# A change to a kernel

A Trainium2 kernel in raw Bass. Each change is traced through the code before it is run; then its result is given, and at the end why.

## The inputs

From the reference program:

~~~python
D_MODEL = 2048
BATCH = 1
SEQ = 256
DEPTH = 1
F32 = jnp.float32
CHUNK = 64
N_META = 16
N_MIXERS = 3
CONV_WIDTH = 31
MLA_HEADS = D_MODEL // 128
MLA_Q_LORA = D_MODEL // 4
MLA_KV_LORA = D_MODEL // 8
MLA_NOPE = 128
MLA_ROPE = 64
MLA_V = 128
ROPE_THETA = 10000.0
Q_BLOCK = 128
HGRN_HEAD_DIM = 128
HGRN_HEADS = D_MODEL // HGRN_HEAD_DIM
HGRN_BLOCK = 16
N_EXPERTS = 32
N_GROUPS = 4
EXPERTS_PER_GROUP = N_EXPERTS // N_GROUPS
TOP_K = 2
EXPERT_FF = D_MODEL // 4
MOE_BLOCK = 256
DEEPNORM_ALPHA = (2 * DEPTH) ** 0.25
DEEPNORM_BETA = (8 * DEPTH) ** -0.25
N_CONV_LAYERS = len(range(0, DEPTH, N_MIXERS))
N_MLA_LAYERS = len(range(1, DEPTH, N_MIXERS))
N_HGRN_LAYERS = len(range(2, DEPTH, N_MIXERS))
LN_EPS = 1e-5
RMS_EPS = 1e-6
kernel_name = 'hybrid_chunk_causal_conv_mla_hgrn2_moe'
~~~

The reference program's inputs, by name, type and shape:

~~~text
x: float32 [1, 256, 2048]
meta_tokens: float32 [16, 2048]
ln_mix_g: float32 [1, 2048]
ln_mix_b: float32 [1, 2048]
ln_ffn_g: float32 [1, 2048]
ln_ffn_b: float32 [1, 2048]
conv_pw1_w: float32 [1, 2048, 4096]
conv_pw1_b: float32 [1, 4096]
conv_dw_w: float32 [1, 31, 2048]
conv_dw_b: float32 [1, 2048]
conv_ln_g: float32 [1, 2048]
conv_ln_b: float32 [1, 2048]
conv_pw2_w: float32 [1, 2048, 2048]
conv_pw2_b: float32 [1, 2048]
mla_wdq: float32 [0, 2048, 512]
mla_q_norm_g: float32 [0, 512]
mla_wuq: float32 [0, 512, 3072]
mla_wdkv: float32 [0, 2048, 320]
mla_kv_norm_g: float32 [0, 256]
mla_wukv: float32 [0, 256, 4096]
mla_wo: float32 [0, 2048, 2048]
hgrn_w_in: float32 [0, 2048, 8192]
hgrn_lb_logits: float32 [1, 2048]
hgrn_norm_g: float32 [0, 128]
hgrn_wo: float32 [0, 2048, 2048]
router_w: float32 [2048, 32]
router_b: float32 [32]
moe_w_gate: float32 [1, 32, 2048, 512]
moe_w_up: float32 [1, 32, 2048, 512]
moe_w_down: float32 [1, 32, 512, 2048]
~~~

## The kernel

This version passes the check below. Parts that the changes do not touch are left out, as marked.

~~~python
import concourse.bass as bass
from concourse import mybir
from concourse.bass import ds
from contextlib import ExitStack
D = 2048
SEQ = 256
META = 16
LEN = META + SEQ
TAPS = 31
E = 32
GROUPS = 4
PER = E // GROUPS
FF = 512
P = 128
KT = D // P
TT = SEQ // P
SLOTS = 64
# ... lines 18 to 21 left out
PAR = 5 + TAPS
RING = 12
# ... lines 24 to 27 left out
QUAD = 4
QUADS = E // QUAD
# ... lines 30 to 39 left out
TERMS = 17
# ... lines 41 to 46 left out
def build(nc, xT_in, x_in, par_in, w1, w2, b2, ln1_g, ln1_b, ln2_g, ln2_b, rw_in, rb_in, wg, wu, wd, out):
    f32, bf16, u32, i32 = mybir.dt.float32, mybir.dt.bfloat16, mybir.dt.uint32, mybir.dt.int32
    f32r = mybir.dt.float32r
    ALU, ACT, AX = mybir.AluOpType, mybir.ActivationFunctionType, mybir.AxisListType
    ctx = ExitStack()
    with ctx:
        def sb(name, shape, dt=f32):
            return ctx.enter_context(nc.sbuf_tensor(name, shape, dt))
        def sem(name):
            return ctx.enter_context(nc.semaphore(name))
        def under(name, shape):
            with nc.sbuf_tensor(name, shape, f32r) as tensor:
                return tensor
# ... lines 60 to 62 left out
        ring_xT = sb("ring", [P, RING * 2048 + KT * LEN])
# ... lines 64 to 69 left out
        s_lo = under("s_lo", [P, KT, SEQ])
        conv = sb("conv", [P, KT, SEQ])
        x_hi = under("x_hi", [P, KT, LEN])
        h = sb("h", [P, TT, D])
        gain_bias_r = under("gain_bias_r", [P, 2, D])
        b2_rows = gain_bias_r[0:2, 1, :]
        ln_parts = gain_bias_r[:, 0, 0:4 * KT].rearrange("p (w a k) -> p w a k", w=2, a=2)
        h_lo_all = sb("h_lo_all", [P, 2, D])
# ... lines 78 to 103 stand in the diff
        stats = sb("stats", [P, TT, 4, 6])
# ... lines 105 to 110 stand in the diff
        grank = sb("grank", [P, GROUPS])
        sel_in = sb("sel_in", [P, TT, E])
        best = sb("best", [P, TT, 8])
# ... lines 114 to 120 left out
        weight = sb("weight", [P, TT, E])
        expert_no = sb("expert_no", [P, E])
        most = sb("most", [P, 1])
        more = sb("more", [P, BLOCKS])
        quads_f = sb("quads_f", [P, 5])
# ... lines 126 to 144 stand in the diff
        def running(j):
            bank = 7 - j % 2
            return ps[:, bank, 0:SEQ], ps[:, bank, SEQ:2 * SEQ]
        def products_of(j):
            return terms[:, SUMMED * (j % 2):SUMMED * (j % 2) + SUMMED, :]
# ... lines 150 to 159 left out
        ps_end = ps[:, 4:6, :]
        ps_gain = ps[:, 0:3, :]
        SCALED_BANK = (6, 7, 3, 4)
# ... lines 163 to 168 stand in the diff
        first_used = sem("first_used")
        freed = [sem(f"freed{s}") for s in range(RING)]
        xT_in_s = [sem(f"xT{q}") for q in range(PIECES[0])]
# ... lines 172 to 182 left out
        s_hi_s, s_lo_s = sem("s_hi_s"), sem("s_lo_s")
        glu_s = sem("glu_s")
# ... lines 185 to 190 stand in the diff
        kept = sem("kept")
        ones_r_s = sem("ones_r_s")
# ... lines 193 to 209 left out
        rows_ps = sem("rows_ps")
# ... lines 211 to 224 left out
        weighted = sem("weighted")
# ... lines 226 to 229 left out
        add_ps = sem("add_ps")
        added = sem("added")
        act_done = sem("act_done")
# ... lines 233 to 241 stand in the diff
        gain2_s, bias2_s = sem("gain2_in"), sem("bias2_in")
        out_dve, out_pool = sem("out_dve"), sem("out_pool")
        out_s = sem("out_s")
        block = ctx.enter_context(nc.Block())
        def wait(eng, s, value):
            if isinstance(value, int) and value <= 0:
                return
            eng.wait_ge(s, value)
# ... lines 250 to 281 left out
        def chunk_used(eng, s, items):
            if not (isinstance(items, int) and items <= 0):
                eng.wait_ge(freed[s], items)
        def last_use(kind, s):
            return s // 4 * 4 + 3 if kind != "down" else s + 1
        def n_is(n, value):
            return isinstance(n, int) and n == value
# ... lines 289 to 294 left out
        UP_END, DOWN_END = 7, 11
        def expert_of(m):
            return m % E
# ... lines 298 to 312 left out
        def _(sp):
# ... lines 314 to 321 left out
            def pw1_chunks(i, xT_v=None):
                for c in range(8):
# ... lines 324 to 329 left out
                    sp.dma_start(ring[:, raw_slot(c), :].rearrange("p (k n) -> p k n", k=KT),
                                 w1_v[:, :, ds(col, P)]).then_inc(arrived[raw_slot(c)], 16)
                    if xT_v is not None and c == 2:
                        sp.dma_start(par[:, :], par_in).then_inc(par_s, 16)
# ... lines 334 to 378 left out
            def second_in_halves(e):
                for half in range(2):
# ... lines 381 to 384 left out
                    for w_v, slot in ((wg_v, 0), (wu_v, 2)):
                        src = w_v[ds(e, 1), 0, :, :].rearrange("o p n -> (o p) n")
                        sp.dma_start(ring[:, slot + half, :], src[:, half * 2048:(half + 1) * 2048]
                                     ).then_inc(arrived[slot + half], 16)
            def expert_chunks(n, e, q, after=None, own=False, ends=False):
# ... lines 390 to 396 left out
                for kind, a, s in LOADS:
# ... lines 398 to 410 left out
                    src = w_v[ds(e, 1), a, :, :].rearrange("o p n -> (o p) n")
# ... lines 412 to 451 left out
            for t, c in ((1, 0), (1, 1), (1, 2), (0, 0), (1, 3), (0, 1), (0, 2), (0, 3)):
                cols = slice(c * 512, (c + 1) * 512)
# ... lines 454 to 457 left out
        def _(pool):
# ... lines 459 to 555 left out
            for c in range(4):
                cols = slice(c * 512, (c + 1) * 512)
# ... lines 558 to 561 left out
        def _(act):
# ... lines 563 to 585 left out
            def gates_of(i):
                for j in range(4):
# ... lines 588 to 611 left out
                    for m in range(BEGUN):
                        k = DVE_TAPS + m
                        tap = par[:, ds(at + 5 + k, 1)]
                        if m == 0:
                            ins = nc.scalar.activation(running(j)[m], u[:, j % 2, k:k + SEQ], ACT.Identity,
                                                       scale=tap, bias=par[:, ds(at + 2, 1)])
                        else:
                            ins = nc.scalar.activation(running(j)[m], u[:, j % 2, k:k + SEQ], ACT.Copy, scale=tap)
                    ins.then_inc(begun, 1)
                    for m in range(SUMMED):
                        k = DVE_TAPS + BEGUN + m
                        ins = nc.scalar.activation(products_of(j)[:, m, :], u[:, j % 2, k:k + SEQ], ACT.Copy,
# ... lines 624 to 630 left out
            def keep_before(i, j):
                tile = 4 * i + j - 1
                act.wait_ge(taps, tile * TILE_OPS + TILE_OPS)
                nc.scalar.activation(conv[:, ds(tile, 1), :].rearrange("p o t -> p (o t)"),
                                     running((j + 3) % 4)[1], ACT.Copy).then_inc(kept, 1)
            gates_of(0)
            act.wait_ge(consts, N_CONSTS)
            nc.scalar.activation(ones_r[:, :], ones[:, :], ACT.Copy).then_inc(ones_r_s, 1)
# ... lines 639 to 656 left out
            nc.scalar.activation(minus_root, rstd_c, ACT.Copy, scale=-0.5).then_inc(root_2, 1)
            preload(ACT.Silu)
            for k in range(KT):
# ... lines 660 to 662 left out
                nc.scalar.activation(conv[:, k, :], conv[:, k, :], ACT.Silu,
                                     scale=par[:, k * PAR + 3:k * PAR + 4],
                                     bias=par[:, k * PAR + 4:k * PAR + 5]).then_inc(silu_c, 1)
            act.wait_ge(cols_s, 64)
            for w, cols in enumerate((gain_k, bias_k)):
                nc.scalar.activation(ln_parts[:, w, 0, :], cols[:, :], ACT.Copy).then_inc(ln_hi, 1)
# ... lines 669 to 678 left out
            for n in range(4):
                t, half = n // 2, n % 2
                act.wait_ge(hT_ps, n + 1)
                nc.scalar.activation(hT[:, 8 * half:8 * half + 8, t * P:(t + 1) * P],
                                     ps[:, 4 * t + 2 * half:4 * t + 2 * half + 2, :]
                                     .rearrange("p b (k c) -> p (b k) c", c=P), ACT.Copy).then_inc(hT_sb, 1)
            act.wait_ge(logits, 1)
            nc.scalar.activation(logit_parts[:, 0:P], ps[:, 0, 0:P], ACT.Copy).then_inc(logit_sb, 1)
            def high_rows(n):
                t, g = n % 2, n // 2
                act.wait_ge(normed, t + 1)
                nc.scalar.activation(h_hi[:, t, 8 * g:8 * g + 8, :], by_k(t, g), ACT.Copy).then_inc(h_hi_s, 1)
# ... lines 691 to 697 left out
            def copy_x(i):
                chunk_used(act, UP_END, QUAD * i)
                for b in range(8):
                    act.wait_ge(x_ps, 8 * i + b + 1)
                    for k in (2 * b, 2 * b + 1):
                        ins = nc.scalar.activation(xgT[:, k, :, :].rearrange("p i s -> p (i s)"),
                                                   ps_x[:, b % 2, k % 2 * 256:(k % 2 + 1) * 256], ACT.Identity,
                                                   scale=gain_k[:, k:k + 1], bias=bias_k[:, k:k + 1])
                    ins.then_inc(x_sb, 1)
            def quad(i, ends=False):
                for q in range(QUAD):
                    n = QUAD * i + q
                    chunk_used(act, UP_END, n + 1)
                    wait(act, mid_done, n)
                    nc.scalar.activation(act_sb, ps_gu[:, q % 2 * 256:q % 2 * 256 + 256], ACT.Silu).then_inc(act_done, 1)
                    if q == QUAD - 1 and ends:
                        break
                    if q == QUAD - 1:
                        copy_x(i + 1)
                    chunk_used(act, DOWN_END, n + 1)
                    wait(act, add_ps, 8 * (2 * i + q // 2))
# ... lines 719 to 726 stand in the diff
            quads = load_quads(act)
            late = load_late(act)
# ... lines 729 to 735 left out
                quad(late + i)
            quad(last, ends=True)
# ... lines 738 to 753 stand in the diff
                act.wait_ge(centred_g, c + 1)
                part = result[:, 1, c * 512:(c + 1) * 512]
                nc.scalar.activation(part, part, ACT.Copy, scale=rstd[:, 1:2]).then_inc(scaled_r, 1)
        @block.vector
        def _(dve):
            n_step, n_root = [0], [0]
            def done(ins):
                n_step[0] += 1
                ins.then_inc(step, 1)
                dve.wait_ge(step, n_step[0])
# ... lines 764 to 768 left out
            def refine(root, var, tmp, signal=None):
# ... lines 770 to 772 left out
                ins = nc.vector.tensor_tensor(root, root, tmp, ALU.mult)
                if signal is None:
                    done(ins)
                else:
                    ins.then_inc(signal, 1)
            done(nc.vector.memset(u[:, :, 0:PAD], 0.0))
            for q in range(PIECES[0]):
                dve.wait_ge(x_hi_s, q + 1)
                part = piece(0, q)
                nc.vector.tensor_tensor(x_lo[:, part, :], xT[:, part, :], x_hi[:, part, :].bitcast(f32),
                                        ALU.subtract).then_inc(x_lo_s, 1)
# ... lines 784 to 790 left out
            def make_u(tile):
                j = tile % 4
                dve.wait_ge(glu_s, tile + 1)
                nc.vector.scalar_tensor_tensor(
                    out=u[:, tile % 2, PAD:PAD + LEN], in0=ps[:, 2 * PAIR_OF[j], 0:LEN],
                    scalar=par[:, tile * PAR:tile * PAR + 1], in1=glu_sig[:, tile % 2, :],
                    op0=ALU.add, op1=ALU.mult).then_inc(made, 1)
            def conv_tile(tile):
# ... lines 799 to 803 left out
                for k in range(DVE_TAPS):
                    dst = sums_ab[k % 2]
                    if k > 1:
                        dve.wait_ge(taps, count + k - 1)
                    nc.vector.scalar_tensor_tensor(out=dst, in0=u[:, tile % 2, k:k + SEQ],
                                                   scalar=par[:, at + 5 + k:at + 6 + k], in1=dst,
                                                   op0=ALU.mult, op1=ALU.add).then_inc(taps, 1)
# ... lines 811 to 815 left out
                nc.vector.tensor_tensor(rest, sums_ab[0], rest, ALU.add).then_inc(taps, 1)
                dve.wait_ge(taps, count + DVE_TAPS + 1)
                if tile == KT - 1:
                    nc.vector.tensor_tensor(conv[:, tile, :], sums_ab[1], rest, ALU.add).then_inc(taps, 1)
                    return
                nc.vector.tensor_tensor(sums_ab[1], sums_ab[1], rest, ALU.add).then_inc(taps, 1)
                dve.wait_ge(taps, count + DVE_TAPS + 2)
                if tile >= SHIFT_TILES:
                    dve.wait_ge(shifted, 1)
                    nc.vector.tensor_tensor(conv[:, tile, :], sums_ab[1], shift, ALU.subtract).then_inc(taps, 1)
                elif tile == 0:
                    nc.vector.tensor_copy(total_c, sums_ab[1]).then_inc(taps, 1)
                else:
                    nc.vector.tensor_tensor(total_c, sums_ab[1], total_c, ALU.add).then_inc(taps, 1)
# ... lines 830 to 839 left out
            def scale_tiles(c):
                a, b = NORMED[c]
                part = conv[:, a:b, :]
                nc.vector.tensor_tensor(part, part, over_tiles(rstd_c, a, b), ALU.mult).then_inc(scaled, 1)
# ... lines 844 to 874 left out
            for cols, dst in ((bias_cols, bias_rw.rearrange("p (k e) -> p k e", e=E)), (gain_cols, rw_k)):
                nc.vector.tensor_tensor(dst, rw_k, cols[:, :].rearrange("p (k o) -> p k o", o=1)
                                        .broadcast_to([P, KT, E]), ALU.mult).then_inc(scaled_rw, 1)
            dve.wait_ge(scaled_rw, 2)
            for a, part in enumerate((bias_rw, rw[:, :])):
                nc.vector.tensor_reduce(row_sums[:, a, :], part.rearrange("p (k e) -> p e k", e=E), AX.X,
                                        ALU.add).then_inc(rows_sum_in, 1)
            for w, cols in enumerate((gain_k, bias_k)):
                dve.wait_ge(ln_hi, w + 1)
                nc.vector.tensor_tensor(ln_parts[:, w, 1, :], cols[:, :], ln_parts[:, w, 0, :].bitcast(f32),
                                        ALU.subtract).then_inc(ln_lo, 1)
            def norm_stats(t):
                for c in range(4 if t == 0 else 0):
                    cols = slice(c * 512, (c + 1) * 512)
                    dve.wait_ge(pw2, c + 1)
                    nc.vector.scalar_tensor_tensor(out=h[:, 0, cols], in0=h[:, 0, cols], scalar=ALPHA, in1=ps[:, c, :],
                                                   op0=ALU.mult, op1=ALU.add).then_inc(raw_0, 1)
                for c in range(4):
                    dve.wait_ge((raw_0, raw_1)[t], c + 1)
                    ins = nc.vector.bn_stats(stats[:, t, c, :], h[:, t, c * 512:(c + 1) * 512])
                done(ins)
                done(nc.vector.bn_aggr(mv[:, t, :], stats[:, t, :, :].rearrange("p c s -> p (c s)")))
                nc.vector.tensor_scalar(mv[:, t, 1:2], mv[:, t, 1:2], LN_EPS, None, ALU.add).then_inc(var_ready, 1)
# ... lines 898 to 902 left out
            def normalise(t):
                dve.wait_ge(hT_ps, 2 + 2 * t)
                nc.vector.tensor_scalar(h[:, t, :], h[:, t, :], mv[:, t, 0:1], rstd[:, t:t + 1],
                                        ALU.subtract, ALU.mult).then_inc(normed, 1)
# ... lines 907 to 920 left out
            for t in range(TT):
                ins = nc.vector.scalar_tensor_tensor(out=ps_raw[:, t, :], in0=ps_raw[:, t, :], scalar=rstd[:, t:t + 1],
                                                     in1=offset[:, t, :], op0=ALU.mult, op1=ALU.add)
            ins.then_inc(logit_sum, 1)
# ... lines 925 to 929 left out
            for t in range(TT):
                for g in range(GROUPS):
                    ins = nc.vector.max(top8[:, t, g, :], sel[:, t, g * PER:(g + 1) * PER])
# ... lines 933 to 943 left out
            for t in range(TT):
                ins = nc.vector.tensor_tensor(
# ... lines 946 to 954 left out
            for k in range(2):
                ins = nc.vector.tensor_tensor((ps_hot, hot[:, 1, :, :])[k], no_b,
                                              best_f[:, :, k:k + 1].broadcast_to([P, TT, E]), ALU.is_equal)
            done(ins)
            nc.vector.tensor_tensor(routed[:, :, :], ps_hot, hot[:, 1, :, :], ALU.add
# ... lines 960 to 963 left out
            done(nc.vector.scalar_tensor_tensor(out=ps_rank0, in0=ps_rank, scalar=1.0,
                                                in1=routed[:, :, :], op0=ALU.add, op1=ALU.mult))
            done(nc.vector.tensor_scalar(ps_rank0, ps_rank0, -1.0, None, ALU.add))
            def pick_slots(i, rank=rank):
                wait(dve, x_ps, 8 * i)
                wait(dve, weighted, i)
                nc.vector.tensor_tensor(
                    pick[:, :, :, :],
                    slot_no[:, ds(block_of(QUAD * i), 1), :].rearrange("p (o i) s -> p o i s", o=1)
                    .broadcast_to([P, TT, QUAD, SLOTS]),
                    rank[:, :, ds(expert_of(QUAD * i), QUAD)].rearrange("p t (i o) -> p t i o", o=1)
                    .broadcast_to([P, TT, QUAD, SLOTS]), ALU.is_equal).then_inc(picked_s, 1)
# ... lines 976 to 978 left out
            done(nc.vector.reduce_max(most[:, :], ps[:, 3, 0:E], AX.X))
            nc.vector.memset(more[:, 0:1], float(QUADS))
            for b in range(1, BLOCKS):
                ins = nc.vector.tensor_scalar(more[:, b:b + 1], most[:, :], float(b * SLOTS), float(QUADS),
# ... lines 983 to 998 left out
            done(nc.vector.tensor_tensor(gsum[:, :], gates[:, 0, :], gates[:, 1, :], ALU.add))
            done(nc.vector.reciprocal(gsum[:, :], gsum[:, :]))
            for k in range(2):
                ins = nc.vector.tensor_tensor(gates[:, k, :], gates[:, k, :], gsum[:, :], ALU.mult)
            done(ins)
            for t in range(TT):
                done(nc.vector.tensor_scalar(weight[:, t, :], hot[:, 0, t, :], gates[:, 0, t:t + 1], None, ALU.mult))
# ... lines 1006 to 1011 stand in the diff
                        continue
                    dve.wait_ge(add_ps, adds + k + 1)
                    part = h[:, k // 4, k % 4 * 512:(k % 4 + 1) * 512]
                    nc.vector.tensor_tensor(part, part, ps_add[:, k % 2, :], ALU.add).then_inc(added, 1)
            def scale_rows(half):
                dve.wait_ge(rows_ps, half + 1)
                dve.wait_ge(h_sum, 2 * half + 2)
                part = h[:, :, half * 1024:(half + 1) * 1024]
                gain_1, bias_1 = (ps[:, bank:bank + 2, :].rearrange("p (o b) n -> p o (b n)", o=1)
                                  .broadcast_to([P, TT, 1024]) for bank in ROWS_BANK)
                nc.vector.scalar_tensor_tensor(out=part, in0=part, scalar=ALPHA, in1=gain_1,
                                               op0=ALU.mult, op1=ALU.mult).then_inc(total_0, 1)
                dve.wait_ge(total_0, 2 * half + 1)
                nc.vector.scalar_tensor_tensor(out=part, in0=bias_1, scalar=ALPHA, in1=part,
                                               op0=ALU.mult, op1=ALU.add).then_inc(total_0, 1)
                dve.wait_ge(total_0, 2 * half + 2)
            def quad(i, ends=False, adds=None):
                if adds is None:
# ... lines 1030 to 1039 stand in the diff
                    n = QUAD * i + q
                    pair = 2 * i + q // 2
# ... lines 1042 to 1051 stand in the diff
                    dve.wait_ge(midT_ps, n + 1)
                    chunk_used(dve, DOWN_END, n)
                    nc.vector.tensor_copy(midT, ps_mid.rearrange("p (c s) -> p c s", c=2)).then_inc(midT_sb, 1)
                    if combines:
                        add_rows((adds, 16 * i)[q // 2], range(4, 8), skip_last=ends and q == 2)
                    if n_is(n, 1):
                        scale_rows(0)
                    if q % 2 == 1:
                        dve.wait_ge(pT_ps, pair + 1)
                        wait(dve, add_ps, 8 * pair)
                        nc.vector.tensor_copy(pickT[:, :, :], ps_pT.rearrange("p (t c) -> p t c", t=TT)
# ... lines 1063 to 1074 stand in the diff
            quads = load_quads(dve)
            late = load_late(dve)
            late_adds = load_late_adds(dve)
# ... lines 1078 to 1083 left out
                    quad(i)
            with dve.Fori(0, QUADS - 1 - MID_QUAD) as i:
                quad(late + i, adds=late_adds + 16 * i)
# ... lines 1087 to 1095 stand in the diff
                    dve.wait_ge(add_ps, adds + 2 * c + t + 1)
                    if c < 3:
                        nc.vector.tensor_tensor(h[:, t, cols], h[:, t, cols], ps_add[:, t, :], ALU.add
                                                ).then_inc(added, 1)
                for t in range(TT):
                    if c < 3:
                        dve.wait_ge(added, adds - 2 + 2 * c + t + 1)
                    ins = nc.vector.bn_stats(stats[:, t, c, :], h[:, t, cols] if c < 3 else ps_end[:, t, :])
                return ins
# ... lines 1105 to 1112 left out
            for t in range(TT):
                ins = nc.vector.bn_aggr(mv[:, t, :], stats[:, t, :, :].rearrange("p c s -> p (c s)"))
            done(ins)
            nc.vector.tensor_scalar(mv[:, :, 1], mv[:, :, 1], LN_EPS, None, ALU.add).then_inc(var_ready, 1)
            def centre(t, c):
                cols = slice(c * 512, (c + 1) * 512)
                src, by = (h[:, t, cols], ps_gain[:, c, :]) if c < 3 else (ps_end[:, t, :], gain[:, cols])
# ... lines 1120 to 1133 left out
            for c in range(5):
                if c < 4:
                    centre(0, c).then_inc(centred_0, 1)
                if c > 0:
                    cols = slice((c - 1) * 512, c * 512)
                    dve.wait_ge(centred_0, c)
                    nc.vector.scalar_tensor_tensor(out=result[:, 0, cols], in0=ps[:, SCALED_BANK[c - 1], :],
                                                   scalar=rstd[:, 0:1], in1=bias[:, cols],
                                                   op0=ALU.mult, op1=ALU.add).then_inc(out_dve, 1)
        @block.tensor
        def _(pe):
# ... lines 1145 to 1170 left out
            def shift_mean():
# ... lines 1172 to 1175 left out
                nc.tensor.matmul(ps_shift, mean_w[:, :], total_c, start=True, stop=True).then_inc(shift_ps, 1)
            def pw1_pass(i, begin=0, shift_at=None):
                for c in range(begin, 8):
# ... lines 1179 to 1184 left out
                    if c % 2 == 0:
                        wait(pe, made, 4 * before_i + before_j + 1)
# ... lines 1187 to 1312 left out
            def gather(i, banks):
                pe.wait_ge(picked_s, i + 1)
                for b in banks:
                    wait(pe, x_sb, 8 * i + b - 1)
                    for kk in range(2):
                        for at, (part, t) in enumerate(((h_hi, 0), (h_hi, 1), (h_lo, 0), (h_lo, 1))):
                            mm = nc.tensor.matmul(ps_x[:, b % 2, kk * 256:(kk + 1) * 256],
                                                  part[:, t, 2 * b + kk, :],
# ... lines 1321 to 1326 stand in the diff
                wait(pe, total_0, 2 * half)
                for at, bank in zip(ROWS_AT, ROWS_BANK):
                    for nb in range(2):
                        cols = slice(half * 1024 + nb * 512, half * 1024 + (nb + 1) * 512)
                        mm = nc.tensor.matmul(ps[:, bank + nb, :], ones_r[at:at + 2, :], rows_r[at:at + 2, cols],
                                              start=True, stop=True)
# ... lines 1333 to 1350 stand in the diff
                    if cb == 3:
                        dst = ps_end[:, t, :]
# ... lines 1353 to 1360 stand in the diff
                    nc.tensor.matmul(ps_end[:, t, :], ident[:, :], h[:, t, 3 * 512:4 * 512], start=True, stop=False)
            def end_down(c, n):
# ... lines 1363 to 1373 stand in the diff
                                              midT[:, f % 2, (f // 2) * SLOTS:(f // 2 + 1) * SLOTS],
                                              ring[:, s, f * 512 + g * 256:f * 512 + (g + 1) * 256],
# ... lines 1376 to 1388 stand in the diff
                for q in range(QUAD):
                    n = QUAD * i + q
# ... lines 1391 to 1396 left out
                    wait(pe, act_done, n)
                    wait(pe, mid_done, n)
                    for m in range(4):
                        g, half = m // 2, m % 2
# ... lines 1401 to 1423 left out
                        for c in range(4):
                            for a, w in enumerate((h[:, half, :], ring[:, RING + half, :]) if in_h else ()):
                                for hh in range(2):
                                    mm = nc.tensor.matmul(
                                        ps_gu[hh * SLOTS:(hh + 1) * SLOTS, a * 256:(a + 1) * 256],
                                        xgT[:, 4 * m + c, q, :], w[:, c * FF + hh * 256:c * FF + (hh + 1) * 256],
                                        start=(m == 0 and c == 0 and a == 0), stop=False)
                            for hh in range(0 if in_h else 2):
                                mm = nc.tensor.matmul(
                                    ps_gu[hh * SLOTS:(hh + 1) * SLOTS, :].rearrange("p (a f) -> p a f", a=2),
# ... lines 1434 to 1439 stand in the diff
                            mm.then_inc(freed[s + 2], 1)
                        if n_is_first(n) and m < 3:
# ... lines 1442 to 1444 left out
                    if n_is(n, 1):
                        rows_part(0)
                    if n_is(n, 2):
# ... lines 1448 to 1452 left out
                    if q % 2 == 1:
                        pe.wait_ge(weighted, i + 1)
# ... lines 1455 to 1461 stand in the diff
                        gather(i + 1, range(0, 4))
                    pe.wait_ge(mid_done, n + 1)
                    wait(pe, midT_sb, n)
                    for c in range(2):
                        src = mid[:, c * P:(c + 1) * P] if ends and q == QUAD - 1 else mid[:, c::2]
                        mm = nc.tensor.transpose(ps_mid[:, c * P:(c + 1) * P], src, ident[:, :])
# ... lines 1468 to 1472 left out
                    if q == QUAD - 1 and not ends:
                        gather(i + 1, range(4, 8))
                    pe.wait_ge(midT_sb, n + 1)
                    if q == QUAD - 1 and ends:
                        end_down(0, n)
                        for c in range(1, 4):
                            end_down(c, n)
                            if c == 1:
                                pe.wait_ge(pT_sb, pair + 1)
# ... lines 1482 to 1489 stand in the diff
                        for nb in range(2):
                            for g in range(2):
                                mm = nc.tensor.matmul(ps_y[g * SLOTS:(g + 1) * SLOTS, nb, :],
                                                      midT[:, f % 2, (f // 2) * SLOTS:(f // 2 + 1) * SLOTS],
# ... lines 1494 to 1515 left out
def kernel(**inputs):
# ... lines 1517 to 1525 left out
    par = np.stack(tiles, axis=0).transpose(2, 1, 0).reshape(P, KT * PAR)
    rw = inp["router_w"].reshape(KT, P, E).transpose(1, 0, 2).reshape(P, KT * E)
# ... lines 1528 to 1541 left out
~~~

## The check

Each version is built for the chip and then run in the instruction-level simulator with its race detector on. The run must end, and the outputs must be finite and agree with the reference within bounds. A version can fail by a data race, a semaphore race, a deadlock, NaN or inf, wrong values, a read of memory that it has not written, or a refusal by the build. The simulator fills memory that was never written with NaN and refuses most reads of bytes that still belong to an earlier tile.

## Change 1, to the kernel above

~~~diff
--- before.py
+++ after.py
@@ -78,26 +78,29 @@
         gain, bias = (conv[:, 8 * a:8 * a + 8, :].rearrange("p k t -> p (k t)") for a in range(2))
         gain_cols, bias_cols = sb("gain_cols", [P, KT]), sb("bias_cols", [P, KT])
         gain_k, bias_k = sb("gain_k", [P, KT]), sb("bias_k", [P, KT])
+        offset = sb("offset", [P, TT, E])
+        y_lo_parts = [under("y_lo_0", [P, 1024])]
+        glu_rw = sb("glu_rw", [P, 2 * LEN + KT * E])
+        glu_sig = glu_rw[:, 0:2 * LEN].rearrange("p (a t) -> p a t", a=2)
+        rw = glu_rw[:, 2 * LEN:2 * LEN + KT * E]
+        y_lo_parts.append(under("y_lo_1", [P, 1024]))
+        par = sb("par", [P, KT * PAR])
+        ones = sb("ones", [P, P])
+        mean_w = sb("mean_w", [P, P])
+        ident_alpha = sb("ident_alpha", [P, P])
         row_sums = sb("row_sums", [P, 2, E])
-        offset = sb("offset", [P, TT, E])
-        par = sb("par", [P, KT * PAR])
-        glu_sig = sb("glu_sig", [P, 2, LEN])
         u = sb("u", [P, 2, PAD + LEN])
         terms_r = under("terms_r", [P, TERMS, SEQ])
         terms = sb("terms", [P, TERMS, SEQ])
         mean_sb, rstd_c, var_c, newton = (terms[:, m, :] for m in range(TERMS - 4, TERMS))
         minus_root, total_c, shift = (terms[:, m, :] for m in range(TERMS - 7, TERMS - 4))
         minus_half = sb("minus_half", [P, TT])
-        ones = sb("ones", [P, P])
-        mean_w = sb("mean_w", [P, P])
         ident = sb("ident", [P, P])
-        ident_alpha = sb("ident_alpha", [P, P])
         b2_cols = sb("b2_cols", [P, KT])
         b2_parts = sb("b2_parts", [P, 2, KT], f32r)
         ones_r = sb("ones_r", [P, P], f32r)
         before = sb("before", [P, P], bf16)
         ones_b = sb("ones_b", [P, P], bf16)
-        rw = sb("rw", [P, KT * E])
         logit_parts = glu_sig[:, 0, 0:SEQ]
         norm_tmp = glu_sig[:, 1, 0:TT]
         rb = sb("rb", [P, E])
@@ -105,6 +108,7 @@
         mv = sb("mv", [P, TT, 2])
         rstd = sb("rstd", [P, TT])
         score = sb("score", [P, TT, E])
+        weight_r = under("weight_r", [P, TT, E, 2])
         sel = sb("sel", [P, TT, E])
         top8 = sb("top8", [P, TT, GROUPS, 8])
         gbest = sb("gbest", [P, TT])
@@ -126,19 +130,23 @@
         quads_i = sb("quads_i", [P, 5], i32)
         slot_no = sb("slot_no", [P, BLOCKS, SLOTS])
         pick = sb("pick", [P, TT, QUAD, SLOTS], f32r)
-        pick_w = sb("pick_w", [P, TT, QUAD, SLOTS])
-        pickT = sb("pickT", [P, TT, P])
+        slots_r = under("slots_r", [P, TT, QUAD, SLOTS])
+        bias_rw = sb("bias_rw", [P, KT * E])
+        pickT = sb("pickT", [P, TT, P], f32r)
+        weight_q = sb("weight_q", [P, TT, QUAD, 2], f32r)
+        gate_slots = sb("gate_slots", [P, QUAD])
         h_hi = terms_r[:, 0:16, :].rearrange("p (t b) (a n) -> p t (b a) n", t=TT, a=2)
         h_lo = gain_bias_r[:, :, :].rearrange("p t (k n) -> p t k n", n=P)
         def by_k(t, g):
             return h[:, t, g * 1024:(g + 1) * 1024].rearrange("p (n c) -> p c n", c=8)
         xgT = conv[:, :, :].rearrange("p k (i s) -> p k i s", i=QUAD)
-        rows_r = under("rows_r", [P, D])
-        y_all = sb("y", [P, D])
-        y = y_all[:, :]
-        bias_rw = pick_w[:, :, :, :].rearrange("p t i s -> p (t i s)")
+        y_hi = sb("y_hi", [P, D], f32r)
+        rows_r = y_hi
+        def y_lo(rows, cols):
+            part = y_lo_parts[cols.start // 1024]
+            return part[rows, cols.start % 1024:cols.start % 1024 + cols.stop - cols.start]
         act_sb, mid = u[:, 0, 0:256], u[:, 1, 0:256]
-        midT = par[:, 0:256].rearrange("p (c s) -> p c s", c=2)
+        midT = terms[:, TERMS - 1, :].rearrange("p (c s) -> p c s", c=2)
         result = ring[:, 0:TT, :]
         wd_end = wd.rearrange("e (f p) n -> e p f n", p=P)
         ps = ctx.enter_context(nc.psum_tensor("ps", [P, 8, 512], f32))
@@ -163,6 +171,7 @@
         ROWS_BANK = (4, 6)
         ROWS_AT = (64, 96)
         ps_gu, ps_mid, ps_pT = ps[:, 0, :], ps[:, 1, 0:256], ps[:, 1, 256:512]
+        ps_gates = ps[:, 1, 0:2 * QUAD].rearrange("p (i w) -> p i w", w=2)
         ps_y, ps_x, ps_add = ps[:, 2:4, :], ps[:, 4:6, :], ps[:, 6:8, :]
         arrived = [sem(f"arrived{s}") for s in range(RING)]
         arrived_odd, arrived_h = sem("arrived_odd"), sem("arrived_h")
@@ -185,6 +194,7 @@
         made = sem("made")
         begun = sem("begun")
         taps = sem("taps")
+        weight_q_s = sem("weight_q_s")
         pool_terms = sem("pool_terms")
         pooled = sem("pooled")
         sums = sem("sums")
@@ -233,9 +243,10 @@
         mid_done = sem("mid_done")
         midT_ps = sem("midT_ps")
         midT_sb = sem("midT_sb")
-        y_sb = [sem("y_sb_act"), sem("y_sb_dve")]
+        y_hi_s, y_lo_s = sem("y_hi_s"), sem("y_lo_s")
+        gates_ps, gates_sb = sem("gates_ps"), sem("gates_sb")
         end_ps = sem("end_ps")
-        end_y = [sem("end_y_act"), sem("end_y_dve")]
+        end_hi, end_lo = sem("end_hi"), sem("end_lo")
         centred_g, scaled_r = sem("centred_g"), sem("scaled_r")
         rstd_2, centred_0, gain_ps = sem("rstd_2"), sem("centred_0"), sem("gain_ps")
         total_0, h_sum = sem("total_0"), sem("h_sum")
@@ -719,8 +730,10 @@
                     if n_is(n, 1):
                         act.wait_ge(rows_ps, 2)
                     half = slice(q % 2 * SLOTS, (q % 2 + 1) * SLOTS)
-                    nc.scalar.activation(y[half, 0:1024], ps_y[0:SLOTS, :, :].rearrange("p b n -> p (b n)"), ACT.Copy
-                                         ).then_inc(y_sb[0], 1)
+                    for g in range(2):
+                        nc.scalar.activation(y_hi[half, g * 1024:(g + 1) * 1024],
+                                             ps_y[g * SLOTS:(g + 1) * SLOTS, :, :].rearrange("p b n -> p (b n)"),
+                                             ACT.Copy).then_inc(y_hi_s, 1)
             act.wait_ge(cols_s, 64)
             copy_x(0)
             quad(0)
@@ -738,16 +751,16 @@
             act.wait_ge(add_ps, 16 * last + 8)
             for c in range(4):
                 act.wait_ge(end_ps, c + 1)
-                nc.scalar.activation(y[SLOTS:P, c * 512:c * 512 + 256], ps_y[0:SLOTS, c % 2, 0:256], ACT.Copy
-                                     ).then_inc(end_y[0], 1)
+                for g in range(2):
+                    nc.scalar.activation(y_hi[SLOTS:P, c * 512 + g * 256:c * 512 + (g + 1) * 256],
+                                         ps_y[g * SLOTS:(g + 1) * SLOTS, c % 2, 0:256], ACT.Copy).then_inc(end_hi, 1)
                 if c == 1:
                     act.wait_ge(gain2_s, 16)
                     act.wait_ge(pT_sb, 2 * last + 2)
                     for b in range(2):
                         nc.scalar.activation(ps_gain[:, b, :], gain[:, b * 512:(b + 1) * 512], ACT.Copy
                                              ).then_inc(gain_ps, 1)
-            act.wait_ge(end_y[0], 3)
-            act.wait_ge(end_y[1], 3)
+            act.wait_ge(end_lo, 3)
             nc.scalar.activation(ps_gain[:, 2, :], gain[:, 2 * 512:3 * 512], ACT.Copy).then_inc(gain_ps, 1)
             act.wait_ge(rstd_2, 1)
             for c in range(4):
@@ -1006,6 +1019,9 @@
                 done(nc.vector.scalar_tensor_tensor(out=weight[:, t, :], in0=hot[:, 1, t, :],
                                                     scalar=gates[:, 1, t:t + 1], in1=weight[:, t, :],
                                                     op0=ALU.mult, op1=ALU.add))
+            done(nc.vector.tensor_copy(weight_r[:, :, :, 0], weight[:, :, :]))
+            done(nc.vector.tensor_tensor(weight_r[:, :, :, 1], weight[:, :, :], weight_r[:, :, :, 0].bitcast(f32),
+                                         ALU.subtract))
             def add_rows(adds, banks, skip_last=False):
                 for k in banks:
                     if skip_last and k % 4 == 3:
@@ -1030,10 +1046,9 @@
                     adds = 16 * i - 8 if not ends else last_adds
                 dve.wait_ge(picked_s, i + 1)
                 wait(dve, pT_ps, 2 * i)
-                nc.vector.tensor_tensor(
-                    pick_w[:, :, :, :], pick[:, :, :, :].bitcast(f32),
-                    weight[:, :, ds(expert_of(QUAD * i), QUAD)].rearrange("p t (i o) -> p t i o", o=1)
-                    .broadcast_to([P, TT, QUAD, SLOTS]), ALU.mult).then_inc(weighted, 1)
+                nc.vector.tensor_copy(slots_r[:, :, :, :], pick[:, :, :, :].bitcast(f32)).then_inc(weighted, 1)
+                nc.vector.tensor_copy(weight_q[:, :, :, :], weight_r[:, :, ds(expert_of(QUAD * i), QUAD), :].bitcast(f32)
+                                      ).then_inc(weight_q_s, 1)
                 if not ends:
                     pick_slots(i + 1)
                 for q in range(QUAD):
@@ -1042,10 +1057,16 @@
                     combines = q % 2 == 0 and not (q == 0 and isinstance(i, int))
                     if ends and q == 2:
                         add_rows(16 * i, range(0, 2))
+                    if q == 0:
+                        dve.wait_ge(gates_ps, i + 1)
+                        nc.vector.tensor_reduce(gate_slots[:, :], ps_gates, AX.X, ALU.add).then_inc(gates_sb, 1)
+                        dve.wait_ge(gates_sb, i + 1)
                     dve.wait_ge(act_done, n + 1)
                     wait(dve, midT_ps, n)
                     up = 256 - q % 2 * 256
-                    nc.vector.tensor_tensor(mid, act_sb, ps_gu[:, up:up + 256], ALU.mult).then_inc(mid_done, 1)
+                    nc.vector.scalar_tensor_tensor(out=mid, in0=act_sb, scalar=gate_slots[:, q:q + 1],
+                                                   in1=ps_gu[:, up:up + 256], op0=ALU.mult, op1=ALU.mult
+                                                   ).then_inc(mid_done, 1)
                     if combines:
                         add_rows((adds, 16 * i)[q // 2], range(2 if ends and q == 2 else 0, 4),
                                  skip_last=ends and q == 2)
@@ -1063,12 +1084,15 @@
                                               ).then_inc(pT_sb, 1)
                     if q == QUAD - 1 and ends:
                         break
-                    chunk_used(dve, DOWN_END, n + 1)
                     wait(dve, add_ps, 8 * pair)
-                    if n_is(n, 1):
-                        dve.wait_ge(rows_ps, 2)
-                    nc.vector.tensor_copy(y[q % 2 * SLOTS:(q % 2 + 1) * SLOTS, 1024:2048],
-                                          ps_y[SLOTS:P, :, :].rearrange("p b n -> p (b n)")).then_inc(y_sb[1], 1)
+                    half = slice(q % 2 * SLOTS, (q % 2 + 1) * SLOTS)
+                    for g in range(2):
+                        cols = slice(g * 1024, (g + 1) * 1024)
+                        dve.wait_ge(y_hi_s, 2 * n + g + 1)
+                        ins = nc.vector.tensor_tensor(
+                            y_lo(half, cols), ps_y[g * SLOTS:(g + 1) * SLOTS, :, :].rearrange("p b n -> p (b n)"),
+                            y_hi[half, cols].bitcast(f32), ALU.subtract)
+                    ins.then_inc(y_lo_s, 1)
                     if n_is(n, 1):
                         scale_rows(1)
             quad(0)
@@ -1087,9 +1111,13 @@
             quad(last, ends=True)
             adds = 16 * last + 8
             def end_rows(c):
-                dve.wait_ge(end_ps, c + 1)
-                nc.vector.tensor_copy(y[SLOTS:P, c * 512 + 256:(c + 1) * 512], ps_y[SLOTS:P, c % 2, 0:256]
-                                      ).then_inc(end_y[1], 1)
+                half = slice(SLOTS, P)
+                for g in range(2):
+                    cols = slice(c * 512 + g * 256, c * 512 + (g + 1) * 256)
+                    dve.wait_ge(end_hi, 2 * c + g + 1)
+                    ins = nc.vector.tensor_tensor(y_lo(half, cols), ps_y[g * SLOTS:(g + 1) * SLOTS, c % 2, 0:256],
+                                                  y_hi[half, cols].bitcast(f32), ALU.subtract)
+                ins.then_inc(end_lo, 1)
             def end_add(c):
                 cols = slice(c * 512, (c + 1) * 512)
                 for t in range(TT):
@@ -1321,6 +1349,16 @@
                                                   pick[:, t, :, :].rearrange("p i s -> p (i s)"),
                                                   start=(at == 0), stop=(at == 3))
                     mm.then_inc(x_ps, 1)
+            def slot_gates(i, n):
+                pe.wait_ge(weighted, i + 1)
+                pe.wait_ge(weight_q_s, i + 1)
+                wait(pe, midT_sb, n)
+                for e in range(QUAD):
+                    for t in range(TT):
+                        mm = nc.tensor.matmul(ps_gates[:, e, :],
+                                              slots_r[:, t, e:e + 1, :].broadcast_to([P, 2, SLOTS]),
+                                              weight_q[:, t, e, :], start=(t == 0), stop=(t == TT - 1))
+                mm.then_inc(gates_ps, 1)
             def rows_part(half):
                 pe.wait_ge(ln_rows_s, 128)
                 pe.wait_ge(pairs_s, 1)
@@ -1333,18 +1371,19 @@
                 mm.then_inc(rows_ps, 1)
             def landed(s, n):
                 pe.wait_ge(arrived[s], 16 * (landed_before(s) + n) + 16)
+            def spread(dst, t, cb, start, stop):
+                cols = slice(cb * 512, (cb + 1) * 512)
+                nc.tensor.matmul(dst, pickT[:, t, :], y_hi[:, cols], start=start, stop=False)
+                return nc.tensor.matmul(dst, pickT[:, t, :], y_lo(slice(0, P), cols), start=False, stop=stop)
             def combine(rows, pairs, adds, banks):
-                pe.wait_ge(y_sb[0], rows)
-                pe.wait_ge(y_sb[1], rows)
+                pe.wait_ge(y_lo_s, rows)
                 pe.wait_ge(pT_sb, pairs)
                 for k in banks:
                     t, cb = k // 4, k % 4
                     wait(pe, added, adds + max(k - 1, 0))
-                    nc.tensor.matmul(ps_add[:, k % 2, :], pickT[:, t, :], y[:, cb * 512:(cb + 1) * 512],
-                                     start=True, stop=True).then_inc(add_ps, 1)
+                    spread(ps_add[:, k % 2, :], t, cb, True, True).then_inc(add_ps, 1)
             def combine_last(rows, pairs, adds, banks):
-                pe.wait_ge(y_sb[0], rows)
-                pe.wait_ge(y_sb[1], rows)
+                pe.wait_ge(y_lo_s, rows)
                 pe.wait_ge(pT_sb, pairs)
                 for k in banks:
                     t, cb = k // 4, k % 4
@@ -1353,8 +1392,7 @@
                     else:
                         dst = ps_add[:, k % 2, :]
                         pe.wait_ge(added, adds + (0, 0, 1, 1, 3, 3, 4)[k])
-                    nc.tensor.matmul(dst, pickT[:, t, :], y[:, cb * 512:(cb + 1) * 512],
-                                     start=(cb < 3), stop=(cb < 3)).then_inc(add_ps, 1)
+                    spread(dst, t, cb, cb < 3, cb < 3).then_inc(add_ps, 1)
             def prime_end(adds):
                 pe.wait_ge(added, adds)
                 for t in range(TT):
@@ -1363,11 +1401,9 @@
                 s = 8 + c
                 landed(s, n if c % 2 == 0 else 0)
                 if c < 2:
-                    pe.wait_ge(y_sb[0], n)
-                    pe.wait_ge(y_sb[1], n)
+                    pe.wait_ge(y_lo_s, n)
                 else:
-                    pe.wait_ge(end_y[0], c - 1)
-                    pe.wait_ge(end_y[1], c - 1)
+                    pe.wait_ge(end_lo, c - 1)
                 for f in range(4):
                     for g in range(2):
                         mm = nc.tensor.matmul(ps_y[g * SLOTS:(g + 1) * SLOTS, c % 2, 0:256],
@@ -1376,13 +1412,11 @@
                                               start=(f == 0), stop=(f == 3))
                 mm.then_inc(end_ps, 1)
             def end_combine(c, adds):
-                pe.wait_ge(end_y[0], c + 1)
-                pe.wait_ge(end_y[1], c + 1)
+                pe.wait_ge(end_lo, c + 1)
                 for t in range(TT):
                     if c < 3:
                         pe.wait_ge(added, adds + 2 * max(c - 1, 0) + (t + 1 if c else 0))
-                    nc.tensor.matmul(ps_add[:, t, :] if c < 3 else ps_end[:, t, :], pickT[:, t, :],
-                                     y[:, c * 512:(c + 1) * 512], start=(c < 3), stop=True).then_inc(add_ps, 1)
+                    spread(ps_add[:, t, :] if c < 3 else ps_end[:, t, :], t, c, c < 3, True).then_inc(add_ps, 1)
             def quad(i, ends=False, adds=None):
                 if adds is None:
                     adds = 16 * i - 8 if not ends else last_adds
@@ -1434,6 +1468,8 @@
                                     xgT[:, 4 * m + c, q, :],
                                     ring[:, pair_of, c * FF + hh * 256:c * FF + (hh + 1) * 256],
                                     start=(m == 0 and c == 0), stop=(m == 3 and c == 3))
+                        if m == 1 and q == 0:
+                            slot_gates(i, n)
                         if m == 1:
                             mm.then_inc(first_used, 1)
                         elif half == 1 or n_is_first(n) or n_is(n, 1) and m == 2:
@@ -1455,7 +1491,8 @@
                         wait(pe, pT_sb, pair)
                         for t in range(TT):
                             mm = nc.tensor.transpose(ps_pT[:, t * P:(t + 1) * P],
-                                                     pick_w[:, t, q - 1:q + 1, :].rearrange("p i s -> p (i s)"),
+                                                     slots_r[:, t, q - 1:q + 1, :].bitcast(f32)
+                                                     .rearrange("p i s -> p (i s)"),
                                                      ident[:, :])
                         mm.then_inc(pT_ps, 1)
                     if q == QUAD - 1 and not ends:
@@ -1482,8 +1519,7 @@
                             end_combine(c - 1, 16 * last + 6)
                         end_combine(3, 16 * last + 6)
                         break
-                    wait(pe, y_sb[0], n)
-                    wait(pe, y_sb[1], n)
+                    wait(pe, y_lo_s, n)
                     for f in range(4):
                         s = 8 + f
                         landed(8 + f // 2 * 2, n)
~~~

### Trace

1. Hunks in order.
- Allocation: `offset` moves; `y_lo_0` lies under `glu_rw`, and `y_lo_1` under `par`, `ones`, `mean_w`, `ident_alpha`, `row_sums`; `glu_sig` and `rw` become views.
- `weight_r` is placed under what follows `score`.
- `pick_w` goes; `slots_r` lies under `bias_rw`. `pickT`, `weight_q` and `y_hi` are f32r, `gate_slots` is new, `rows_r = y_hi`, and `midT` moves to `terms[:, 16]`.
- `ps_gates` is bank 1, columns 0:8.
- Semaphores: `weight_q_s`, `y_hi_s`, `y_lo_s`, `gates_ps`, `gates_sb`, `end_hi`, `end_lo` are new; `y_sb` and `end_y` go.
- ACT: copies both halves of `ps_y` to `y_hi`, likewise at the end.
- DVE: builds `weight_r`, `slots_r`, `weight_q`; reduces `ps_gates`; scales `mid` by the gate; writes `y_lo` residuals.
- PE: `slot_gates`, `spread` with two matmuls, transposes from `slots_r`, new waits.

2. Overlays. `under` frees its space on return, so later tensors cover it.
- `y_lo_0` is 4096 B; `glu_rw` is (544 + 512)*4 = 4224 B. It stays inside.
- `y_lo_1` is 4096 B; 576*4 = 2304, plus 3*512, plus `row_sums` 256, gives 4096 exactly, so `u` (holding `act_sb`, `mid`) is untouched.
- `weight_r` is 2*32*2*4 = 512 B, and `sel` 256 plus `top8` 256 gives 512; `gbest` is untouched.
- `slots_r` is 2048 B and `bias_rw` is 2048 B.
Net growth is `weight_q` 64 B and `gate_slots` 16 B. The total cannot be formed.

3. Are the covered tensors dead? `bias_rw` feeds `row_sums` before routing, `sel` and `top8` serve expert choice before `weight`, and `rw` and `logit_parts` serve the logits. `par` scales conv and SiLU, and `midT` has left it. The visible copy of `ones` goes to `ones_r` early, and `rows_part` reads `ones_r`. `norm_tmp` is `glu_sig[:, 1, 0:TT]`, elements 272 and 273 of `glu_rw`, inside `y_lo_0`. A final refinement that uses it would come after `bn_stats` of c=3, which waits for both last `add_ps` increments; PE has read all of `y_lo` by then. Readers in left-out lines cannot be checked.

4. `midT` in `terms[:, 16, :]`: `h_hi` covers `terms_r[:, 0:16]`, so index 16 is free of it. That row was `newton`, used with the conv statistics. 256 elements match `[2, 128]`.

5. `rows_r = y_hi`: the rows read are 64:66 and 96:98. At n=0 ACT writes `y_hi[0:64]`. At n=1 it would write 64:128, but `if n_is(n, 1): act.wait_ge(rows_ps, 2)` comes first. The DVE wait on `rows_ps` could go because DVE now writes `y_lo`, not these bytes.

6. `slot_gates` shape: the stationary operand `[P, 2, 64]` gives 128 columns, the moving one is `weight_q[:, t, e, :]` of 2, the output `[128, 2]`. Both operands are f32r, written by DVE as f32r. Partition hh*64+s receives the gate of slot s, which matches `ps_gu[hh * SLOTS:(hh + 1) * SLOTS]`. The reduction over w adds high and low parts. Each e has one group, closed before the next starts, so clearing the bank's written-bits breaks no partial sum (the Trainium skill's PSUM page: `first_mm` clears bits, not data). The open `ps_gu` group sits in bank 0, so the insertion at m=1 leaves it intact.

7. Does `slot_gates` meet another use of bank 1? At n=4i, `wait(pe, midT_sb, n)` covers the DVE read of `ps_mid` for n-1. The `pickT` copy of pair 2i-1 follows that read on DVE, so this wait does not cover it. `pe.wait_ge(weighted, i + 1)` does: that increment belongs to a later DVE instruction, and the skill states VectorE's queue is strict FIFO, with the next unwaited operation held by DRAIN. Between them DVE also waits on `y_hi_s`. In the other direction, PE's next write to bank 1 waits `mid_done` n+1, which follows the reduction. No collision is found.

8. Can the new waits form a cycle? For i=0: DVE copies `slots_r` and `weight_q`, and `pick_slots(1)` needs `x_ps` 8 from `gather(0)`. PE reaches m=1 with weighted 1, weight_q_s 1, midT_sb 0. Then gates_ps is 1 and DVE proceeds. For i=1, n=4: weighted 2 needs DVE to finish n=3, whose `y_lo` needs `y_hi_s` 8 and hence down matmuls of n=3, issued in the previous trip, and add_ps 8. DVE has already passed add_ps 8 in `add_rows` at q=2. Would a combine placed before m=1 wait for adds that DVE makes after `mid_done`? Those adds already need the completed up matmuls through `act_done`, so such a combine would block with or without the gates. Last trip, i=last: the same, with gates_ps last + 1.

9. Reuse. `slots_r` is rewritten after `wait(dve, pT_ps, 2 * i)`, and `slot_gates` of the old quad precedes those transposes. `weight_q` is rewritten after DVE saw the old `gates_ps`. `pick` is rewritten after `x_ps` 8(i+1) and `weighted` i+1. `gate_slots` is read after `dve.wait_ge(gates_sb, i + 1)`, which answers the skill's warning of a stale per-partition scalar behind a reduction.

10. `y_hi`/`y_lo`: ACT increments `y_hi_s` twice per n and DVE waits 2n+g+1. While DVE reads partitions 0:64 of banks 2:4, ACT reads 64:128: different quadrants, allowed by the skill. The DVE inputs are one PSUM and one SBUF operand, so the two-SBUF-input quadrant rule is not met. PE waits `y_lo_s` n before rewriting `ps_y`; each `y_lo_s` increment follows both `y_hi` copies, so ACT's reads are covered too. Overwriting y rows is held by `add_ps` on ACT and again on DVE.

11. End: `y_lo_s` reaches 4*last+3, equal to n in `end_down`. `end_hi` steps by 2 and is awaited as 2c+g+1; `end_lo` steps by 1. `end_down(2)` waits end_lo 1 and `end_down(3)` waits 2, freeing their banks. ACT's `ps_gain[:, 2, :]` write to bank 2 waits end_lo 3, after c=2 is read. ACT waits for it after its own end_hi increments of c=3, so no cycle is visible. A `y_lo` slice at c*512+g*256 never crosses 1024.

12. `spread`: start on the high part, accumulation of the low part, stop as given; for cb=3 the primed `ps_end` group continues with start False. One `add_ps` increment rides on the second matmul. `pickT` is now 0/1 and the gate enters once, through `mid`, linear through the down projection. Empty slots have gate 0. The values agree.

13. The riskiest access is the `ps_gates` write in bank 1 beside the `pickT` copy; `pe.wait_ge(weighted, i + 1)` closes it. What remains is left-out readers of the overlaid tensors and builder acceptance of the broadcast stationary operand. No printed line shows a fault, so the forecast is a pass.

Verdict before the run: it passes the check (chance of passing: 77 in 100).

### Result

The version was refused by the build.

~~~text
AssertionError: matmul: the stationary operand (lhsT) lowers to [[512, 128], [0, 2], [1, 64]], which must be a [K, M] pattern with exactly one free dimension (got 3 dims including the partition dim); slice or rearrange lhsT so its free dims merge (the compiler back end: "RHS AP can only have one free dimension")
  line 1171, in build: @block.tensor
  line 1538, in _: quad(0)
  line 1472, in quad: slot_gates(i, n)
  line 1358, in slot_gates: mm = nc.tensor.matmul(ps_gates[:, e, :],
~~~

## Trying a fix

The message prints the stationary operand of the matmul in `slot_gates` as `[[512, 128], [0, 2], [1, 64]]`. A partition row of `slots_r` has TT*QUAD*SLOTS = 2*4*64 = 512 elements over 128 partitions, and the indexes fix t and e. `[0, 2]` is the repeat made by `.broadcast_to([P, 2, SLOTS])`, `[1, 64]` the slots. Step 0 and step 1 cannot merge, so two free dimensions remain where one is allowed. Steps 6 and 13 took the pattern for 128 columns. The repair must still put each gate on partitions 0:64 and 64:128: one 64-column matmul per half does so without a larger `slots_r`. The float32 views give it the form of the 64-column matmuls into `ps_gu`. Of the other changed stationary operands, the `pickT` rows are plain, and the transposes merge two adjacent experts.

~~~diff
--- before.py
+++ after.py
@@ -1355,8 +1355,10 @@
                 wait(pe, midT_sb, n)
                 for e in range(QUAD):
-                    for t in range(TT):
-                        mm = nc.tensor.matmul(ps_gates[:, e, :],
-                                              slots_r[:, t, e:e + 1, :].broadcast_to([P, 2, SLOTS]),
-                                              weight_q[:, t, e, :], start=(t == 0), stop=(t == TT - 1))
+                    for hh in range(2):
+                        for t in range(TT):
+                            mm = nc.tensor.matmul(ps_gates[hh * SLOTS:(hh + 1) * SLOTS, e, :],
+                                                  slots_r[:, t, e, :].bitcast(f32),
+                                                  weight_q[:, t, e, :].bitcast(f32),
+                                                  start=(t == 0), stop=(t == TT - 1))
                 mm.then_inc(gates_ps, 1)
             def rows_part(half):
~~~

Each stationary operand is now `[128, 64]` with one free dimension. The halves write different quadrants, and each two-matmul group closes before the next begins, so no written-bit clear breaks a sum. The last matmul still carries the one `gates_ps` increment, and no space is added. The float32 view reads the same stored parts, so the gate values hold. The remaining risk is a later fault that this early refusal hid, in left-out readers of overlaid tensors or in ordering. Chance of passing: 73 in 100.

The patched version passed the check.

The run confirms that the `[0, 2]` free dimension was the build's objection and that nothing hidden behind it fails the check; the patched version was not run on a chip. The patch cures the fault: each half gets its gates from a legal operand. It gives up f32r on these matmuls and issues 16 per quad where the change had 8. No run tested the float32 views alone. "Steps 6 and 13 took the pattern for 128 columns" is false of step 13, which left "builder acceptance of the broadcast stationary operand" open.

## Why change 1 failed

The deciding rule comes from the build's message: the stationary operand must be `[K, M]` with exactly one free dimension. Before the change no printed matmul had a broadcast stationary operand: the 128-column slice of `pick_w` that the transposes took has adjacent blocks, which merge.

On a chip. The build refuses this version, so no program exists and nothing reaches a chip.

The trace in hindsight. Step 6 went wrong. It wrote that "the stationary operand `[P, 2, 64]` gives 128 columns" and counted elements without writing down the steps. Step 13 named the open point and still forecast a pass, although the printed line was enough to lower the pattern. Its sentence "No printed line shows a fault" is false: the `broadcast_to` line in `slot_gates` is printed and is the one refused. The printed neighbours show the contrast. `xgT[:, 4 * m + c, q, :]` has one free dimension, and the old transpose slice `pick_w[:, t, q - 1:q + 1, :]` has step 64 over 64 elements, which does merge.

Step 7 also leaned on DRAIN to hold the next unwaited operation. The Trainium skill's Vector engine page says that a next op which is not held starts earlier, so that part of the argument proves nothing. The trace named no fault, and the patched version passed with the same waits around bank 1.

To carry over. When a change gives a matmul a new stationary operand, write its [step, count] pairs and check that the free dimensions merge into one. A `broadcast_to` that puts a step-0 dimension of count 2 before the contiguous one does not merge, even when the column total is a legal 128.
